# A change to a kernel

A Trainium2 kernel in Tile for eight cores. Each change is traced through the code before it is run; then its result is given, and at the end why.

## The inputs

From the reference program:

~~~python
D_MODEL = 1024
BATCH = 1
SEQ = 256
DEPTH = 1
HEAD_DIM = 128
H_DELTA = D_MODEL // HEAD_DIM
DK_DELTA = HEAD_DIM
DV_DELTA = HEAD_DIM
CONV_WIDTH = 4
CHUNK = 64
H_DIFF = D_MODEL // HEAD_DIM
DH_DIFF = HEAD_DIM // 2
DV_DIFF = HEAD_DIM
Q_BLOCK = 128
N_BUCKETS = 32
MAX_DISTANCE = 128
N_EXPERTS = 32
TOP_K = 4
D_FF = D_MODEL
SWIGLU_LIMIT = 7.0
SWIGLU_ALPHA = 1.702
EXPERT_BLOCK = 256
EPS = 1e-6
W_DELTA_QK = H_DELTA * DK_DELTA
W_DELTA_V = H_DELTA * DV_DELTA
W_DIFF_QK = H_DIFF * 2 * DH_DIFF
W_DIFF_V = H_DIFF * DV_DIFF
CONV_CH = 2 * W_DELTA_QK + W_DELTA_V
IN_SPLITS = (W_DELTA_QK, W_DELTA_QK, W_DELTA_V, W_DELTA_V, H_DELTA, H_DELTA,
             W_DIFF_QK, W_DIFF_QK, W_DIFF_V, D_MODEL, D_MODEL)
D_IN = sum(IN_SPLITS)
kernel_name = 'hybrid_gdn_diffattn_moe_block'
_drawn_inputs = setup_float32
def setup_float32(seed: int = 0) -> dict:
    key = jax.random.key(0)
    ks = jax.random.split(key, 24)
    def nrm(k, shape, scale):
        return scale * jax.random.normal(k, shape, jnp.float32)
    dt = jnp.exp(jax.random.uniform(ks[5], (DEPTH, H_DELTA), jnp.float32, math.log(1e-3), math.log(1e-1)))
    return {
        'x': nrm(ks[0], (BATCH, SEQ, D_MODEL), 1.0),
        'g_mix': 1.0 + nrm(ks[1], (DEPTH, D_MODEL), 0.02),
        'w_in': nrm(ks[2], (DEPTH, D_MODEL, D_IN), D_MODEL ** -0.5),
        'b_gate': nrm(ks[3], (DEPTH, 2, D_MODEL), 0.1),
        'conv_w': nrm(ks[4], (DEPTH, CONV_WIDTH, CONV_CH), CONV_WIDTH ** -0.5),
        'a_log': jnp.log(jax.random.uniform(ks[6], (DEPTH, H_DELTA), jnp.float32, 1.0, 16.0)),
        'dt_bias': dt + jnp.log(-jnp.expm1(-dt)),
        'g_delta_out': 1.0 + nrm(ks[7], (DEPTH, DV_DELTA), 0.02),
        'q_norm': 1.0 + nrm(ks[8], (DEPTH, DH_DIFF), 0.02),
        'k_norm': 1.0 + nrm(ks[9], (DEPTH, DH_DIFF), 0.02),
        'lambda_q1': nrm(ks[10], (DEPTH, DH_DIFF), 0.1),
        'lambda_k1': nrm(ks[11], (DEPTH, DH_DIFF), 0.1),
        'lambda_q2': nrm(ks[12], (DEPTH, DH_DIFF), 0.1),
        'lambda_k2': nrm(ks[13], (DEPTH, DH_DIFF), 0.1),
        'g_subln': 1.0 + nrm(ks[14], (DEPTH, DV_DIFF), 0.02),
        'rel_bias': nrm(ks[15], (N_BUCKETS, H_DIFF), 0.5),
        'w_o': nrm(ks[16], (DEPTH, D_MODEL, D_MODEL), D_MODEL ** -0.5),
        'g_ffn': 1.0 + nrm(ks[17], (DEPTH, D_MODEL), 0.02),
        'w_router': nrm(ks[18], (DEPTH, D_MODEL, N_EXPERTS), D_MODEL ** -0.5),
        'b_router': nrm(ks[19], (DEPTH, N_EXPERTS), 0.01),
        'w_up': nrm(ks[20], (DEPTH, N_EXPERTS, D_MODEL, 2 * D_FF), D_MODEL ** -0.5),
        'b_up': nrm(ks[21], (DEPTH, N_EXPERTS, 2 * D_FF), 0.02),
        'w_down': nrm(ks[22], (DEPTH, N_EXPERTS, D_FF, D_MODEL), D_FF ** -0.5),
        'b_down': nrm(ks[23], (DEPTH, N_EXPERTS, D_MODEL), 0.02),
    }
def setup_float32(seed=0):
    import zlib
    import numpy as np
    out = dict(_drawn_inputs(seed))
    spreads = {}
    factors = {'lambda_q1': 5.385, 'b_up': 5.65, 'b_down': 6.483, 'g_delta_out': 3.145}
    for name, (base, spread) in spreads.items():
        noise = np.random.default_rng([zlib.crc32(name.encode()), seed]).standard_normal(out[name].shape)
        drawn = base * np.exp(spread * noise) if base else spread * noise
        out[name] = __import__('jax').numpy.asarray(drawn.astype(out[name].dtype))
    for name, factor in factors.items():
        out[name] = (out[name] * factor).astype(out[name].dtype)
    return out
def setup_inputs():
    return {k: jnp.asarray(v).astype(jnp.bfloat16) for k, v in setup_float32(0).items()}
~~~

## The kernel

This version passes the check below. Parts that the changes do not touch are left out, as marked.

~~~python
from contextlib import ExitStack
import numpy as np
import ml_dtypes
import concourse.bass as bass
from concourse import mybir
BF = mybir.dt.bfloat16
HF = mybir.dt.float16
F32 = mybir.dt.float32
A = mybir.AluOpType
ACT = mybir.ActivationFunctionType
AX = mybir.AxisListType
ET = mybir.EngineType
EPS = 1e-6
ALL = [list(range(8))]
CAP = 64
def input_shard_spec():
    a = ("core_a", "core_b", "hbm")
    return {
        "w_up": (None, a, None, None),
        "w_down": (None, a, None, None),
        "b_up": (None, a, None),
        "b_down": (None, a, None),
        "w_o": (None, a, None),
        "a_log": (None, a),
        "dt_bias": (None, a),
        "rel_bias": (None, a),
    }
def _pack(cols):
    off, o = {}, 0
    for k, v in cols.items():
# ... lines 31 to 33 left out
def _consts():
# ... lines 35 to 37 left out
    keep["ones"] = np.ones((128, 128))
# ... lines 39 to 42 left out
    keep["iota"] = np.broadcast_to(np.arange(1, CAP + 1)[None, :], (128, CAP))
# ... lines 44 to 46 left out
    for n, s in enumerate([1, 2, 4, 8, 16, 32, 64]):
# ... lines 48 to 52 left out
    oh = np.zeros((32, 384), np.float32)
    for m in range(256):
        oh[bucket[255 - m], m] = 1
    s4 = np.zeros((4, 2, 4, CAP), np.float32)
    for k in range(4):
        s4[k, 0, k, :] = 1
        s4[k, 1, k, :] = 2
    bf = ml_dtypes.bfloat16
    return _pack(keep), _pack(mixc), oh.astype(bf), s4.reshape(4, 8 * CAP).astype(bf), np.eye(128).astype(np.float16)
def kernel(tc, ins, outs):
    nc = tc.nc
    V, S, T, G, SP = nc.vector, nc.scalar, nc.tensor, nc.gpsimd, nc.sync
    out = outs[0]
    (ck, koff), (cm, moff), coh, cs4, cid = _consts()
    h_k = nc.inline_tensor(ck, name="cst_k")
    h_m = nc.inline_tensor(cm, name="cst_m")
    h_oh = nc.inline_tensor(coh, name="cst_oh")
    h_s4 = nc.inline_tensor(cs4, name="cst_s4")
    h_id = nc.inline_tensor(cid, name="cst_id")
    pid = nc.partition_id()
    def dep(a, b):
        tc.add_manual_dep(
            a.ins, b.ins.name,
            mybir.DependencyInfo(mybir.DependencyClass.Sync, mybir.DependencyReason.DATA), reason="order")
    with ExitStack() as st:
        cp = st.enter_context(tc.sbuf_pool(name="cp", bufs=1))
        wp = st.enter_context(tc.sbuf_pool(name="wp", bufs=28))
        cur = [cp]
        ps = st.enter_context(tc.psum_pool(name="ps", bufs=1))
        def sb(shape, dt, name, tag=None, bufs=None):
            return cur[0].tile(shape, dt, name=name, tag=tag or name, bufs=bufs)
        def big(shape, dt, name):
            return wp.tile(shape, dt, name=name, tag="w")
        def bank(shape, dt, name, tag="b", bufs=8):
            return ps.tile(shape, dt, name=name, tag=tag, bufs=bufs)
        CK = sb([128, ck.shape[1]], HF, "CK")
        ident = sb([128, 128], HF, "ident")
        identb = sb([128, 128], BF, "identb")
        xo = sb([32, 1024], BF, "xo")
        bup = sb([4, 2048], BF, "bup")
        bdn = sb([4, 1024], BF, "bdn")
        s4 = sb([4, 8, CAP], BF, "s4")
        rowT = sb([128, 40], F32, "rowT")
# ... lines 96 to 99 left out
        hrow = hrowf[:].bitcast(BF)
        wrg = sb([128, 8, 32], F32, "wrg")
        br = sb([32, 32], BF, "br")
        mst = ExitStack()
        cur[0] = mst.enter_context(tc.sbuf_pool(name="mx", bufs=1))
        def ckc(n):
            a, b = koff[n]
            return CK[:, a:b]
        CM = sb([128, cm.shape[1]], HF, "CM")
        def cc(n):
            a, b = moff[n]
# ... lines 111 to 117 stand in the diff
        w3 = ins["w_in"][0].rearrange("(k p) c -> p k c", p=128)
        wba = sb([128, 8, 16], BF, "wba")
        cw = ins["conv_w"][0]
        chain = []
        def load_wi(i):
            d = SP.dma_start(out=wi[i], in_=w3[:, :, bass.ds(pid * 128 + offs[i], 128)])
# ... lines 124 to 173 stand in the diff
            src = ins["w_up"][0, e].rearrange("(h k p) c -> h p k c", p=128, k=4)
            for pr in range(2):
                for kh in range(2):
                    for b in range(2):
                        c = pr * 2 + b
                        w = wp.tile([128, 4, 512], BF, name=f"wu{e}_{c}_{kh}", tag="w")
                        d = SP.dma_start(out=w[:], in_=src[kh][:, :, c * 512:(c + 1) * 512])
                        dep(d, chain[-3])
                        chain.append(d)
                        wu[e][c][kh] = w
            for c in range(4):
                w = wp.tile([128, 2, 1024], BF, name=f"wd{e}_{c}", tag="w")
                d = SP.dma_start(out=w[:], in_=ins["w_down"][0, e, c * 256:(c + 1) * 256, :].rearrange("(k p) c -> p k c", p=128))
                dep(d, chain[-3])
                chain.append(d)
                wd[e][c] = w
        bulk(0)
# ... lines 191 to 197 stand in the diff
        qkg = sb([128, 2], F32, "qkg")
        hT = sb([128, 8, 256], HF, "hT", tag="x4", bufs=2)
        ss = sb([128, 2], F32, "ss")
        rs = sb([128, 2], F32, "rs")
        rsd = sb([128, 2, 128], F32, "rsd")
        rsb = sb([128, 256], F32, "rsb")
        jk = sb([128, 1024], BF, "jk", tag="f2", bufs=3)
        G1 = sb([128, 256], F32, "G1")
        G2 = sb([128, 256], F32, "G2")
        def sig(e):
            S.activation(e, e, ACT.Exp, scale=-1.0)
            S.activation(e, e, ACT.Ln, bias=1.0)
            S.activation(e, e, ACT.Exp, scale=-1.0)
        def rsq(dst, src, scale):
            S.activation(dst, src, ACT.Ln, bias=epsT[:, 0:1], scale=scale)
            S.activation(dst, dst, ACT.Exp, scale=-0.5)
        def proj(dst, i, ks=range(8)):
            for k in ks:
                T.matmul(dst, lhsT=wi[i][:, k, :], rhs=hT[:, k, :], start=(k == 0), stop=(k == 7))
        sh = {}
        idf = sb([128, 128], F32, "idf")
        def conv(g):
            pc = bank([128, 256], F32, f"pc{g}")
            for j in range(4):
# ... lines 222 to 256 stand in the diff
            T.matmul(pkq[:, 0:2, :], lhsT=kn[:, 0:128], rhs=qn[:], start=True, stop=True)
            T.matmul(pkq[:, 2, :], lhsT=kn[:, 128:256], rhs=qn[:, 128:256], start=True, stop=True)
            yield
# ... lines 260 to 266 stand in the diff
            V.tensor_tensor(xpad[:, 2, 3:259], pj[:], rsb[:], A.mult)
            pc = conv(2)
            yield
# ... lines 270 to 281 stand in the diff
            for t in range(2):
                T.transpose(out=pv[:, t, :], in_=sv[:, t * 128:(t + 1) * 128], identity=ident[:])
            T.transpose(out=pv[:, 2, :], in_=sh["AT"][:, 1, :], identity=ident[:])
            yield
# ... lines 286 to 297 stand in the diff
            T.transpose(out=pr[:, 0:8], in_=rows[:], identity=identb[0:8, 0:8])
            V.tensor_copy(rowT[:, 0:8], pr[:, 0:8])
            pT = [bank([128, 4, 256], BF, f"pT{kk}") for kk in range(2)]
            for t in range(2):
                for k in range(8):
                    T.transpose(out=pT[k // 4][:, k % 4, t * 128:(t + 1) * 128], in_=x_sb[:, t, k * 128:(k + 1) * 128], identity=identb[:])
            for t in range(2):
                S.activation(jk[:], x_sb[:, t, :], ACT.Square, accum_out=ss[:, t:t + 1])
            for k in range(8):
                gk = rowT[:, k:k + 1]
                if k not in (3, 6):
                    V.tensor_scalar(hT[:, k, :], pT[k // 4][:, k % 4, :], gk, None, A.mult)
                else:
                    S.activation(hT[:, k, :], pT[k // 4][:, k % 4, :], ACT.Copy, scale=gk)
# ... lines 312 to 314 left out
            pj = bank([128, 256], F32, "pjk")
            proj(pj[:], 0)
# ... lines 317 to 343 stand in the diff
            sh["kn"] = kn_t
            kn = kn_t
# ... lines 346 to 351 stand in the diff
            ATm = sb([128, 7, 2, 128], HF, "ATm")
            for n in range(2):
                V.tensor_tensor(ATm[:, n], AT[:, 0:3:2, :], cc(f"m{n}").unsqueeze(1).to_broadcast([128, 2, 128]), A.mult)
            for n in range(3, 7):
                G.tensor_tensor(ATm[:, n], AT[:, 0:3:2, :], cc(f"m{n}").unsqueeze(1).to_broadcast([128, 2, 128]), A.mult)
            TTc, Tc = [None, None], [None, None]
            def ev(c, dst, src):
                if c == 0:
                    V.tensor_copy(dst, src)
                else:
                    S.copy(dst, src)
            for c in range(2):
                pP = bank([128, 128], F32, f"pP0{c}")
                T.matmul(pP[:], lhsT=ident[:], rhs=ident[:], start=True, stop=False)
                T.matmul(pP[:], lhsT=ATm[:, 0, c, :], rhs=ident[:], start=False, stop=True)
                TTc[c] = sb([128, 128], HF, f"TT0{c}", tag=f"TT{c}", bufs=2)
                V.tensor_tensor(TTc[c][:], ident[:], ATm[:, 0, c, :], A.add)
                Tc[c] = sb([128, 128], HF, f"T0{c}", tag=f"T{c}", bufs=2)
                ev(c, Tc[c][:], pP[:])
            V.tensor_tensor(ATm[:, 2], AT[:, 0:3:2, :], cc("m2").unsqueeze(1).to_broadcast([128, 2, 128]), A.mult)
            sh["AT"] = AT
            for n in range(1, 7):
                IP = [None, None]
                for c in range(2):
                    pP = bank([128, 128], F32, f"pP{n}{c}")
                    T.matmul(pP[:], lhsT=ident[:], rhs=ident[:], start=True, stop=False)
                    T.matmul(pP[:], lhsT=ATm[:, n, c, :], rhs=Tc[c][:], start=False, stop=True)
                    IP[c] = sb([128, 128], HF, f"IP{n}{c}", tag=f"IP{c}", bufs=2)
                    ev(c, IP[c][:], pP[:])
                yield
                for c in range(2):
                    p2 = bank([128, 2, 128], F32, f"pT{n}{c}")
                    if n < 6:
                        T.matmul(p2[:, 0, :], lhsT=TTc[c][:], rhs=IP[c][:], start=True, stop=True)
                        Tc[c] = sb([128, 128], HF, f"T{n}{c}", tag=f"T{c}", bufs=2)
                    T.matmul(p2[:, 1, :], lhsT=IP[c][:], rhs=TTc[c][:], start=True, stop=True)
                    TTc[c] = sb([128, 128], HF, f"TT{n}{c}", tag=f"TT{c}", bufs=2)
# ... lines 389 to 392 left out
            v2, nA, QKT = sh["v2"], sh["nA"], sh["QKT"]
            ww = sb([128, 2, 128], HF, "ww")
            BT = sb([128, 128], HF, "BT")
# ... lines 396 to 398 left out
            S.copy(BT[:], pw1[:, 1, :])
# ... lines 400 to 409 left out
            so = sb([128, 256], BF, "so")
            S.activation(so[:], po[:], ACT.Square)
            og1 = sb([128, 256], F32, "og1")
# ... lines 413 to 420 stand in the diff
            mixT = sb([128, 256], HF, "mixT")
            V.tensor_tensor(mixT[:], og1[:], sh["od"][:], A.add)
            part = sb([128, 2, 1024], HF, "part", tag="x4", bufs=2)
            for t in range(2):
                for h in range(2):
                    px = bank([128, 512], F32, f"px{t}{h}")
                    T.matmul(px[:], lhsT=mixT[:, t * 128:(t + 1) * 128], rhs=wo[:, h * 512:(h + 1) * 512], start=True, stop=True)
                    if h == 0:
                        V.tensor_copy(part[:, t, h * 512:(h + 1) * 512], px[:])
                    else:
                        S.copy(part[:, t, h * 512:(h + 1) * 512], px[:])
            sh["part"] = part
        def decay():
            V.tensor_copy(trif[:, 0:128], cc("tri"))
            pba = bank([128, 2, 16], F32, "pba")
# ... lines 436 to 441 stand in the diff
            beta = sb([128, 2], F32, "beta")
            av = sb([128, 2], F32, "av")
# ... lines 444 to 447 left out
            V.tensor_copy(adf[:], adt[:])
            V.tensor_scalar(av[:], ba[:, :, 1], adf[:, 1:2], None, A.add)
            V.tensor_scalar(beta[:], ba[:, :, 0], -40.0, None, A.max)
            S.activation(ab[:], av[:], ACT.Abs)
            S.activation(ab[:], ab[:], ACT.Exp, scale=-1.0)
            S.activation(ea[:], adf[:, 0:1], ACT.Exp)
            S.activation(ab[:], ab[:], ACT.Ln, bias=1.0)
            V.scalar_tensor_tensor(gg[:], av[:], 0.0, ab[:], A.max, A.add)
            V.tensor_scalar(gg[:], gg[:], ea[:, 0:1], -1.0, A.mult, A.mult)
# ... lines 457 to 470 stand in the diff
            sh["E"] = E
            V.tensor_scalar(E[:, 0:2, :].rearrange("p a b -> p (a b)"), pg[:, 0:256], gcc[:, 0:1], 0.0, A.subtract, A.min)
            V.tensor_scalar(E[:, 2, :], pg[:, 128:256], gcc[:, 1:2], 0.0, A.subtract, A.min)
            S.activation(E[:], E[:], ACT.Exp)
            yield
            V.scalar_tensor_tensor(E[:, 0, :], E[:, 0, :], beta[:, 0:1], cc("tri"), A.mult, A.mult)
# ... lines 477 to 483 stand in the diff
            V.tensor_copy(fb[:], pf[:])
            V.memset(fb[:, 256:384], -60000.0)
            fd = nc.dram_tensor("fd_scratch", [1, 384], HF)
            fw = G.dma_start(out=fd[:, :], in_=fb[:])
# ... lines 488 to 507 stand in the diff
            T.matmul(pnd[:], lhsT=cc("bd"), rhs=sqd[:], start=True, stop=True)
            yield
# ... lines 510 to 515 stand in the diff
            pvd = bank([128, 2, 128], F32, "pvd")
            for t in range(2):
# ... lines 518 to 521 left out
            vd = sb([128, 2, 128], HF, "vd")
            for t in range(2):
# ... lines 524 to 530 stand in the diff
                T.matmul(pS[:, 128:384], lhsT=cc("J"), rhs=Hk[:], start=False, stop=False)
                ms = slice(m * 64, m * 64 + 64)
                T.matmul(pS[:, 0:128], lhsT=qkd[ms, 0, 0:128], rhs=qkd[ms, 1, 0:128], start=False, stop=False)
                T.matmul(pS[:, 128:384], lhsT=qkd[ms, 0, 128:256], rhs=qkd[ms, 1, :], start=False, stop=True)
                for t, sl in enumerate([slice(0, 128), slice(128, 384)]):
                    V.tensor_reduce(mx[:, m, t:t + 1], pS[:, sl], AX.X, A.max, negate=True)
                yield
                for t, sl in enumerate([slice(0, 128), slice(128, 384)]):
                    S.activation(P1[:, m, sl], pS[:, sl], ACT.Exp, bias=mx[:, m, t:t + 1], accum_out=zs[:, m, t:t + 1])
# ... lines 540 to 543 left out
            V.tensor_tensor(lp[:], lmb[:, 0:2, :], lmb[:, 2:4, :], A.mult)
            V.tensor_reduce(ld[:], lp[:], AX.X, A.add)
            S.activation(ld[:], ld[:], ACT.Exp)
            V.tensor_scalar(nlam[:], ld[:, 0:1], ld[:, 1:2], 0.2, A.subtract, A.add)
# ... lines 548 to 550 left out
            at = sb([128, 384], HF, "at")
            for t, sl in enumerate([slice(0, 128), slice(128, 384)]):
                V.tensor_scalar(P1[:, 1, sl], P1[:, 1, sl], zs[:, 1, t:t + 1], None, A.mult)
                V.scalar_tensor_tensor(at[:, sl], P1[:, 0, sl], zs[:, 0, t:t + 1], P1[:, 1, sl], A.mult, A.add)
                yield
            pat = bank([128, 3, 128], HF, "pat")
            for i in range(3):
                T.transpose(out=pat[:, i, :], in_=at[:, i * 128:(i + 1) * 128], identity=ident[:])
            atT = sb([128, 3, 128], HF, "atT")
            S.copy(atT[:], pat[:])
# ... lines 561 to 563 left out
            T.matmul(pod[:, 128:256], lhsT=vd[:, 1, :], rhs=atT[:, 2, :], start=False, stop=True)
            sod = sb([128, 256], BF, "sod")
# ... lines 566 to 588 stand in the diff
                yield
            sig(sg[:])
# ... lines 591 to 617 stand in the diff
        recv = sb([128, 2, 1024], HF, "recv", tag="x4", bufs=2)
        with tc.collective(replica_groups=ALL, shared_outs=[recv[:]], sems=1) as c:
# ... lines 620 to 623 left out
        for k in range(8):
            T.matmul(pxt[:, k], lhsT=xo[:, k * 128:(k + 1) * 128], rhs=ident[0:32, 0:32], start=(k == 0), stop=False)
        for k in range(8):
            for t in range(2):
# ... lines 628 to 651 stand in the diff
        V.tensor_scalar(nm[:], mx8[:, 0:1], -1.0, None, A.mult)
        V.memset(mx8[:, 4:8], 3e38)
        lr = sb([32, 32], F32, "lr")
# ... lines 655 to 667 stand in the diff
            inc = c.remote_dma_broadcast_einops(hgf[:], hrowf[:], remote_sem=c.sems[0],
                                                repeat="R (t p) f -> S (R p) t f", sizes={"p": 16})
            c.wait_inc(c.sems[0], inc, acquire=[hgf[:]])
        mst.close()
        cur[0] = st.enter_context(tc.sbuf_pool(name="moe", bufs=1, reuse_waits="tile"))
        wl = sb([128, 2, 4], F32, "wl")
        for t in range(2):
            V.tensor_copy(wl[:, t, :], hgf[:, t, bass.ds(pid * 4 + 512, 4)])
# ... lines 676 to 678 left out
        T.matmul(ppos[:, 0, :], lhsT=ckc("su"), rhs=mk[:, 0, :], start=True, stop=True)
        T.matmul(ppos[:, 1, :], lhsT=ckc("ones"), rhs=mk[:, 0, :], start=True, stop=False)
        T.matmul(ppos[:, 1, :], lhsT=ckc("su"), rhs=mk[:, 1, :], start=False, stop=True)
        posm = sb([128, 2, 4], F32, "posm")
        V.scalar_tensor_tensor(posm[:], ppos[:], 1.0, mk[:], A.add, A.mult)
# ... lines 684 to 691 stand in the diff
            for t in range(2):
                T.matmul(pgx[:], lhsT=hg[:, t, k * 128:(k + 1) * 128], rhs=Pm[:, t], start=(t == 0), stop=(t == 1))
            gk = rowT[:, 20 + k:21 + k]
            if k % 2 == 0:
                V.tensor_scalar(xsT[:, k], pgx[:], gk, None, A.mult)
            else:
                S.activation(xsT[:, k], pgx[:], ACT.Copy, scale=gk)
        part2 = sb([128, 2, 1024], BF, "part2")
        PwT = sb([128, 4, 256], BF, "PwT")
        def combine_weights():
            for t in range(2):
                for e in range(4):
                    V.tensor_scalar(Pw[:, t, e], ckc("iota").unsqueeze(1).to_broadcast([128, 2, CAP]), posm[:, t, e:e + 1],
                                    wl[:, t, e:e + 1], A.is_equal, A.mult)
            pPw = bank([128, 4, 256], BF, "pPw")
            for e in range(4):
                for t in range(2):
                    T.transpose(out=pPw[:, e, t * 128:(t + 1) * 128], in_=Pw[:, t, e, :, :].rearrange("p a b -> p (a b)"), identity=identb[:])
# ... lines 710 to 726 stand in the diff
            ac = sb([128, 256], BF, f"ac{e}{pr}", tag="ac", bufs=2)
            V.tensor_scalar(gm[:], pu[:, 0::2], 7.0, None, A.min)
            S.activation(tg[:], gm[:], ACT.Tanh, scale=0.851)
            V.tensor_scalar(lc[:], pu[:, 1::2], -7.0, 7.0, A.max, A.min)
            V.scalar_tensor_tensor(lc[:], lc[:], 1.0, gm[:], A.add, A.mult)
            V.scalar_tensor_tensor(ac[:], tg[:], 1.0, lc[:], A.add, A.mult)
            acs[e, pr] = ac
        def tr(e, pr):
# ... lines 735 to 755 stand in the diff
                for b in range(2):
                    if e == 0:
                        acc[t][b] = bank([128, 512], F32, f"acc{t}{b}")
# ... lines 759 to 774 stand in the diff
            S.copy(part2[:, t, 512:1024], acc[t][1][:])
        recv2 = sb([128, 2, 1024], BF, "recv2")
# ... lines 777 to 782 left out
        for h in range(2):
            sl = slice(h * 512, (h + 1) * 512)
            pr2 = bank([32, 512], F32, f"pr2{h}")
            for t in range(2):
                T.matmul(pr2[:], lhsT=ckc(f"selr{t}"), rhs=recv2[:, t, sl], start=(t == 0), stop=(t == 1))
            V.tensor_tensor(orow[:, sl], pr2[:], x2r[:, sl], A.add)
# ... lines 789 to 792 left out
        for t in range(2):
            (SP if t == 0 else S).dma_start(out=out[0, t * 128:(t + 1) * 128, :], in_=og[:, t, :])
~~~

## The check

Each version is built for the chip and then run in the instruction-level simulator with its race detector on. The run must end, and the outputs must be finite and agree with the reference within bounds. A version can fail by a data race, a semaphore race, a deadlock, NaN or inf, wrong values, a read of memory that it has not written, or a refusal by the build. The simulator fills memory that was never written with NaN and refuses most reads of bytes that still belong to an earlier tile. Tile gives a tile its slot at its first write; tiles of one tag take their slots in the order in which the code first writes them, while other ready work may be reordered; a deadlock over slots is found when the kernel is built.

## Change 1, to the kernel above

~~~diff
--- before.py
+++ after.py
@@ -111,7 +111,7 @@
             return CM[:, a:b]
         x_sb = sb([128, 2, 1024], BF, "x_sb", tag="x4", bufs=2)
         rows = sb([8, 128], BF, "rows")
-        rowsB = sb([26, 128], BF, "rowsB")
+        rowsB = sb([14, 128], BF, "rowsB")
         wib = [big([128, 2, 8, 128], BF, f"wi{i}") for i in range(5)]
         wi = [wib[i // 2][:, i % 2] for i in range(9)]
         offs = [1024, 0, 2048, 5136, 4112, 6160, 3072, 7184, 8208]
@@ -124,50 +124,55 @@
             if len(chain) >= 3:
                 dep(d, chain[-3])
             chain.append(d)
+        rowsC = sb([12, 128], BF, "rowsC")
+        adt = sb([128, 2], BF, "adt")
+        lmb = sb([128, 4, 64], BF, "lmb")
+        rb = sb([32, 1], BF, "rb")
+        oh = sb([32, 384], BF, "oh")
+        wo = sb([128, 1024], BF, "wo")
+        wr = sb([128, 8, 32], BF, "wr")
         for t in range(2):
             SP.dma_start(out=x_sb[:, t, :], in_=ins["x"][0, t * 128:(t + 1) * 128, :])
         S.dma_start(out=ident[:], in_=h_id[:])
         S.dma_start(out=rows[0:8, :], in_=ins["g_mix"].rearrange("o (k c) -> (o k) c", k=8))
         S.preload_act_table_set("natural_log_exp_and_others")
         load_wi(0)
+        for g in (1, 0, 2):
+            G.dma_start(out=rowsC[4 * g:4 + 4 * g, :], in_=cw[:, bass.ds(pid * 128 + g * 1024, 128)])
         load_wi(1)
-        for g in (1, 0, 2):
-            G.dma_start(out=rowsB[4 * g:4 + 4 * g, :], in_=cw[:, bass.ds(pid * 128 + g * 1024, 128)])
-        G.dma_start(out=rowsB[12:20, :], in_=ins["g_ffn"].rearrange("o (k c) -> (o k) c", k=8))
+        SP.dma_start(out=wba[:], in_=w3[:, :, 4096:4112])
+        G.dma_start(out=adt[:, 0:1], in_=ins["a_log"][:, :].partition_broadcast(128)[:, 0, :])
+        G.dma_start(out=adt[:, 1:2], in_=ins["dt_bias"][:, :].partition_broadcast(128)[:, 0, :])
+        G.dma_start(out=CM[:], in_=h_m[:])
+        G.dma_start(out=rb[:], in_=ins["rel_bias"][:, :])
+        load_wi(3)
+        G.dma_start(out=oh[:], in_=h_oh[:])
         for i, n in enumerate(["q_norm", "k_norm"]):
             for m in range(2):
-                G.dma_start(out=rowsB[20 + i:21 + i, m * 64:(m + 1) * 64], in_=ins[n][:, :])
-        G.dma_start(out=rowsB[22:24, :], in_=ins["b_gate"][0, :, bass.ds(pid * 128, 128)])
-        G.dma_start(out=rowsB[24:25, :], in_=ins["g_delta_out"][:, :])
-        G.dma_start(out=rowsB[25:26, :], in_=ins["g_subln"][:, :])
-        G.dma_start(out=CM[:], in_=h_m[:])
-        G.dma_start(out=CK[:], in_=h_k[:])
+                G.dma_start(out=rowsB[8 + i:9 + i, m * 64:(m + 1) * 64], in_=ins[n][:, :])
+        load_wi(4)
+        SP.dma_start(out=rowsB[10:12, :], in_=ins["b_gate"][0, :, bass.ds(pid * 128, 128)])
+        SP.dma_start(out=rowsB[12:13, :], in_=ins["g_delta_out"][:, :])
         load_wi(2)
-        SP.dma_start(out=wba[:], in_=w3[:, :, 4096:4112])
-        for i in range(3, 9):
-            load_wi(i)
-        adt = sb([128, 2], BF, "adt")
-        G.dma_start(out=adt[:, 0:1], in_=ins["a_log"][:, :].partition_broadcast(128)[:, 0, :])
-        G.dma_start(out=adt[:, 1:2], in_=ins["dt_bias"][:, :].partition_broadcast(128)[:, 0, :])
-        lmb = sb([128, 4, 64], BF, "lmb")
-        rb = sb([32, 1], BF, "rb")
-        G.dma_start(out=rb[:], in_=ins["rel_bias"][:, :])
-        oh = sb([32, 384], BF, "oh")
-        G.dma_start(out=oh[:], in_=h_oh[:])
+        SP.dma_start(out=rowsB[13:14, :], in_=ins["g_subln"][:, :])
+        SP.dma_start(out=rowsB[0:8, :], in_=ins["g_ffn"].rearrange("o (k c) -> (o k) c", k=8))
+        load_wi(5)
         for i, n in enumerate(["lambda_q1", "lambda_q2", "lambda_k1", "lambda_k2"]):
-            G.dma_start(out=lmb[:, i, :], in_=ins[n][:, :].partition_broadcast(128)[:, 0, :])
-        wo = sb([128, 1024], BF, "wo")
+            (G if i % 2 else SP).dma_start(out=lmb[:, i, :], in_=ins[n][:, :].partition_broadcast(128)[:, 0, :])
+        load_wi(6)
+        SP.dma_start(out=wr[:], in_=ins["w_router"][0].rearrange("(k p) e -> p k e", p=128))
+        load_wi(7)
+        for t in range(2):
+            SP.dma_start(out=xo[t * 16:(t + 1) * 16, :], in_=ins["x"][0, bass.ds(pid * 16 + t * 128, 16), :])
+        load_wi(8)
+        SP.dma_start(out=CK[:], in_=h_k[:])
         d = SP.dma_start(out=wo[:], in_=ins["w_o"][0])
         dep(d, chain[-3])
         chain.append(d)
-        for t in range(2):
-            G.dma_start(out=xo[t * 16:(t + 1) * 16, :], in_=ins["x"][0, bass.ds(pid * 16 + t * 128, 16), :])
-        wr = sb([128, 8, 32], BF, "wr")
-        G.dma_start(out=wr[:], in_=ins["w_router"][0].rearrange("(k p) e -> p k e", p=128))
-        G.dma_start(out=br[:], in_=ins["b_router"][:, :].partition_broadcast(32)[:, 0, :])
-        G.dma_start(out=bup[:], in_=ins["b_up"][0])
-        G.dma_start(out=bdn[:], in_=ins["b_down"][0])
-        G.dma_start(out=s4[:].rearrange("k a c -> k (a c)"), in_=h_s4[:])
+        SP.dma_start(out=br[:], in_=ins["b_router"][:, :].partition_broadcast(32)[:, 0, :])
+        SP.dma_start(out=bup[:], in_=ins["b_up"][0])
+        SP.dma_start(out=bdn[:], in_=ins["b_down"][0])
+        SP.dma_start(out=s4[:].rearrange("k a c -> k (a c)"), in_=h_s4[:])
         wu = [[[None] * 2 for _ in range(4)] for _ in range(4)]
         wd = [[None] * 4 for _ in range(4)]
         def bulk(e):
@@ -191,7 +196,7 @@
         bulk(1)
         trif = sb([128, 256], F32, "trif")
         epsT = sb([128, 1], F32, "epsT")
-        one1 = sb([1, 128], HF, "one1")
+        ones = sb([128, 128], HF, "ones")
         xpad = sb([128, 3, 260], HF, "xpad")
         ident2 = sb([128, 2, 128], HF, "ident2")
         dg = sb([128, 12, 128], HF, "dg")
@@ -222,35 +227,32 @@
                 T.matmul(pc[:], lhsT=dg[:, g * 4 + j, :], rhs=xpad[:, g, j:j + 256], start=(j == 0), stop=(j == 3))
             return pc
         def silu_a(g, pc):
-            th = sb([128, 256], F32, f"th{g}")
+            th = sb([128, 256], F32, f"th{g}", tag="th", bufs=2)
             V.tensor_scalar(th[:], pc[:], -40.0, None, A.max)
-            S.activation(th[:], th[:], ACT.Exp, scale=-1.0)
+            sig(th[:])
             sh[f"th{g}"] = th
         def l2(src, dst, n):
             sq = sb([128, 256], BF, f"sq{n}")
             S.activation(sq[:], src[:], ACT.Square)
             pn = bank([128, 256], F32, f"pn{n}")
-            T.matmul(pn[:], lhsT=ckc("ones"), rhs=sq[:], start=True, stop=True)
-            yield
-            rn = sb([128, 256], F32, f"rn{n}")
+            T.matmul(pn[:], lhsT=ones[:], rhs=sq[:], start=True, stop=True)
+            yield
+            rn = sb([128, 256], F32, f"rn{n}", tag="rn", bufs=2)
             rsq(rn[:], pn[:], 1.0)
             yield
             V.tensor_tensor(dst[:], src[:], rn[:], A.mult)
-        def qv():
+        def qch():
             V.tensor_tensor(xpad[:, 0, 3:259], sh["pjq"][:], rsb[:], A.mult)
             pc = conv(0)
             yield
             silu_a(0, pc)
             yield
             th = sh["th0"]
-            S.activation(th[:], th[:], ACT.Ln, bias=1.0)
-            S.activation(th[:], th[:], ACT.Exp, scale=-1.0)
-            yield
             sq_ = sb([128, 256], F32, "sq_")
             V.tensor_tensor(sq_[:], th[:], pc[:], A.mult)
-            yield
             qn = sb([128, 256], HF, "qn")
             yield from l2(sq_, qn, "q")
+            sh["qn"] = qn
             yield
             pkq = bank([128, 3, 128], F32, "pkq")
             kn = sh["kn"]
@@ -260,7 +262,7 @@
             QKT = sb([128, 3, 128], HF, "QKT")
             V.scalar_tensor_tensor(QKT[:], pkq[:], 128 ** -0.5, sh["E"][:], A.mult, A.mult)
             sh["QKT"] = QKT
-            yield
+        def vch():
             pj = bank([128, 256], F32, "pjv")
             proj(pj[:], 2)
             yield
@@ -270,12 +272,11 @@
             silu_a(2, pc)
             yield
             th = sh["th2"]
-            S.activation(th[:], th[:], ACT.Ln, bias=1.0)
-            S.activation(th[:], th[:], ACT.Exp, scale=-1.0)
-            yield
             sv = sb([128, 256], HF, "sv")
             V.tensor_tensor(sv[:], th[:], pc[:], A.mult)
-            yield
+            sh["sv"] = sv
+        def vtr():
+            sv = sh["sv"]
             v2 = sb([128, 2, 128], HF, "v2")
             nA = sb([128, 128], HF, "nA")
             pv = bank([128, 3, 128], HF, "pv")
@@ -286,12 +287,11 @@
             V.tensor_copy(v2[:], pv[:, 0:2, :])
             S.activation(nA[:], pv[:, 2, :], ACT.Copy, scale=-1.0)
             sh["v2"], sh["nA"] = v2, nA
-            yield
         def main():
             V.memset(epsT[:], EPS)
             V.memset(trif[:, 128:256], 1.0)
             V.memset(xpad[:, :, 0:3], 0.0)
-            V.memset(one1[:], 1.0)
+            V.memset(ones[:], 1.0)
             V.tensor_copy(identb[:], ident[:])
             V.tensor_copy(idf[:], ident[:])
             pr = bank([128, 34], BF, "pr")
@@ -317,27 +317,26 @@
             prs = bank([128, 256], F32, "prs")
             T.matmul(prs[:], lhsT=trif[:, 128:256], rhs=rsd[:].rearrange("p a b -> p (a b)"), start=True, stop=True)
             S.copy(rsb[:], prs[:])
+            prC = bank([128, 12], BF, "prC")
+            T.transpose(out=prC[:], in_=rowsC[:], identity=identb[0:12, 0:12])
+            V.tensor_copy(rowT[:, 8:20], prC[:])
+            for j in (4, 5, 6, 7):
+                V.tensor_scalar(dg[:, j, :], ident[:], rowT[:, 8 + j:9 + j], None, A.mult)
+            V.tensor_tensor(xpad[:, 1, 3:259], pj[:], rsb[:], A.mult)
             pjq = bank([128, 256], F32, "pjq")
             proj(pjq[:], 1)
             sh["pjq"] = pjq
-            V.tensor_tensor(xpad[:, 1, 3:259], pj[:], rsb[:], A.mult)
-            prB = bank([128, 26], BF, "prB")
-            T.transpose(out=prB[:], in_=rowsB[:], identity=identb[0:26, 0:26])
-            V.tensor_copy(rowT[:, 8:34], prB[:])
-            for j in (4, 5, 6, 7):
+            pc = conv(1)
+            yield
+            for j in (0, 1, 2, 3):
                 V.tensor_scalar(dg[:, j, :], ident[:], rowT[:, 8 + j:9 + j], None, A.mult)
-            for j in (0, 1, 2, 3, 8, 9, 10, 11):
+            for j in (8, 9, 10, 11):
                 G.tensor_scalar(dg[:, j, :], ident[:], rowT[:, 8 + j:9 + j], None, A.mult)
+            silu_a(1, pc)
+            yield
+            S_ = sh["th1"]
             sk = sb([128, 256], F32, "sk")
-            pc = conv(1)
-            silu_a(1, pc)
-            yield
-            S_ = sh["th1"]
-            S.activation(S_[:], S_[:], ACT.Ln, bias=1.0)
-            S.activation(S_[:], S_[:], ACT.Exp, scale=-1.0)
-            yield
             V.tensor_tensor(sk[:], S_[:], pc[:], A.mult)
-            yield
             kn_t = sb([128, 256], HF, "kn_t")
             for _ in l2(sk, kn_t, "k"):
                 yield
@@ -346,6 +345,7 @@
             pkk = bank([128, 3, 128], F32, "pkk")
             T.matmul(pkk[:, 0:2, :], lhsT=kn[:, 0:128], rhs=kn[:], start=True, stop=True)
             T.matmul(pkk[:, 2, :], lhsT=kn[:, 128:256], rhs=kn[:, 128:256], start=True, stop=True)
+            yield
             E = sh["E"]
             AT = sb([128, 3, 128], HF, "AT")
             V.tensor_tensor(AT[:], pkk[:], E[:], A.mult)
@@ -413,8 +413,8 @@
             V.tensor_tensor(og1[:], po[:], G1[:], A.mult)
             yield
             pno = bank([128, 256], F32, "pno")
-            T.matmul(pno[:], lhsT=ckc("ones"), rhs=so[:], start=True, stop=True)
-            rno = sb([128, 256], F32, "rno")
+            T.matmul(pno[:], lhsT=ones[:], rhs=so[:], start=True, stop=True)
+            rno = sb([128, 256], F32, "rno", tag="rn", bufs=2)
             rsq(rno[:], pno[:], 1.0 / 128)
             yield
             V.tensor_tensor(og1[:], og1[:], rno[:], A.mult)
@@ -436,6 +436,7 @@
             for t in range(2):
                 for k in range(8):
                     T.matmul(pba[:, t, :], lhsT=hT[:, k, t * 128:(t + 1) * 128], rhs=wba[:, k, :], start=(k == 0), stop=(k == 7))
+            yield
             ba = sb([128, 2, 2], F32, "ba")
             for t in range(2):
                 V.tensor_scalar(ba[:, t, :].unsqueeze(2), pba[:, t].rearrange("p (b h) -> p b h", b=2)[:, :, bass.ds(pid, 1)], rs[:, t:t + 1], None, A.mult)
@@ -457,14 +458,15 @@
             gb2 = sb([128, 2, 128], F32, "gb2")
             for t in range(2):
                 V.tensor_copy(gb2[:, t, :], gg[:, t:t + 1].to_broadcast([128, 128]))
-            yield
             sig(beta[:])
+            yield
             pg = bank([128, 258], F32, "pg")
             T.matmul(pg[:, 0:256], lhsT=gb2[:, 0, :], rhs=trif[:], start=True, stop=False)
             T.matmul(pg[:, 128:256], lhsT=gb2[:, 1, :], rhs=trif[:, 0:128], start=False, stop=False)
             T.matmul(pg[:, 256:257], lhsT=trif[:, 0:128], rhs=gg[:, 0:1], start=False, stop=False)
             T.matmul(pg[:, 257:258], lhsT=trif[:, 128:256], rhs=gg[:, 0:1], start=False, stop=False)
             T.matmul(pg[:, 257:258], lhsT=trif[:, 0:128], rhs=gg[:, 1:2], start=False, stop=True)
+            yield
             gcc = sb([128, 2], F32, "gcc")
             V.tensor_copy(gcc[:], pg[:, 256:258])
             E = sb([128, 3, 128], F32, "E")
@@ -477,7 +479,16 @@
             V.tensor_scalar(E[:, 1, :], E[:, 1, :], beta[:, 0:1], None, A.mult)
             V.scalar_tensor_tensor(E[:, 2, :], E[:, 2, :], beta[:, 1:2], cc("tri"), A.mult, A.mult)
             yield
-        def side():
+        gs8 = sb([128, 1], F32, "gs8")
+        def rowprep():
+            prB = bank([128, 14], BF, "prB")
+            T.transpose(out=prB[:], in_=rowsB[:], identity=identb[0:14, 0:14])
+            V.tensor_copy(rowT[:, 20:34], prB[:])
+            V.tensor_scalar(qkg[:, 0:1], rowT[:, 28:29], 0.125, None, A.mult)
+            V.tensor_copy(qkg[:, 1:2], rowT[:, 29:30])
+            V.tensor_scalar(gs8[:], rowT[:, 33:34], 0.8, None, A.mult)
+            yield
+        def bias():
             pf = bank([1, 384], F32, "pf")
             T.matmul(pf[:], lhsT=rb[:], rhs=oh[:], start=True, stop=True)
             fb = sb([1, 384], HF, "fb")
@@ -488,20 +499,16 @@
             Hk = sb([128, 256], HF, "Hk")
             fr = G.dma_start(out=Hk[:], in_=bass.AP(fd, 0, [[1, 128], [1, 256]]))
             dep(fr, fw)
-            V.tensor_scalar(qkg[:, 0:1], rowT[:, 28:29], 0.125, None, A.mult)
-            V.tensor_copy(qkg[:, 1:2], rowT[:, 29:30])
-            gs8 = sb([128, 1], F32, "gs8")
-            V.tensor_scalar(gs8[:], rowT[:, 33:34], 0.8, None, A.mult)
-            yield
+            sh["Hk"] = Hk
+            yield
+        def diff():
             qkd = sb([128, 2, 256], HF, "qkd")
             qks = sb([128, 2, 256], F32, "qks", tag="f2", bufs=3)
-            for i, slot in enumerate([4, 3]):
+            for i, slot in ((1, 3), (0, 4)):
                 pd = bank([128, 256], F32, f"pd{i}")
-                proj(pd[:], slot, range(0, 4))
+                proj(pd[:], slot)
                 yield
-                proj(pd[:], slot, range(4, 8))
                 V.tensor_tensor(qks[:, i, :], pd[:], rsb[:], A.mult)
-                yield
             sqd = sb([128, 2, 256], BF, "sqd")
             S.activation(sqd[:], qks[:], ACT.Square)
             pnd = bank([128, 2, 256], F32, "pnd")
@@ -510,6 +517,7 @@
             rnd = sb([128, 2, 256], F32, "rnd", tag="f2", bufs=3)
             rsq(rnd[:], pnd[:], 1.0 / 64)
             yield
+            Hk = sh["Hk"]
             for i in range(2):
                 V.scalar_tensor_tensor(qkd[:, i, :], qks[:, i, :], qkg[:, i:i + 1], rnd[:, i, :], A.mult, A.mult)
             yield
@@ -524,7 +532,7 @@
                 S.activation(vd[:, t, :], pvd[:, t, :], ACT.Copy, scale=rs[:, t:t + 1])
             mx = sb([128, 2, 2], F32, "mx")
             zs = sb([128, 2, 2], F32, "zs")
-            P1 = sb([128, 2, 384], F32, "P1", tag="s3")
+            P1 = sb([128, 2, 384], F32, "P1")
             for m in range(2):
                 pS = bank([128, 384], F32, f"pS{m}")
                 T.matmul(pS[:, 0:128], lhsT=cc("J"), rhs=Hk[:, 128:256], start=True, stop=False)
@@ -566,23 +574,24 @@
             S.activation(sod[:], pod[:], ACT.Square)
             yield
             pnod = bank([128, 256], F32, "pnod")
-            T.matmul(pnod[:], lhsT=ckc("ones"), rhs=sod[:], start=True, stop=True)
+            T.matmul(pnod[:], lhsT=ones[:], rhs=sod[:], start=True, stop=True)
             od = sb([128, 256], F32, "od")
-            rod = sb([128, 256], F32, "rod")
+            rod = sb([128, 256], F32, "rod", tag="rn", bufs=2)
             rsq(rod[:], pnod[:], 1.0 / 128)
             V.tensor_tensor(od[:], pod[:], rod[:], A.mult)
+            V.tensor_tensor(od[:], od[:], G2[:], A.mult)
             sh["od"] = od
             yield
+        def gates():
             za = sb([128, 256], F32, "za")
-            sg = sb([128, 3, 256], F32, "sg", tag="s3")
+            sg = sb([128, 3, 256], F32, "sg")
             for q in range(3):
                 pz = bank([128, 256], F32, f"pz{q}")
-                proj(pz[:], 6 + q, range(0, 4))
+                proj(pz[:], 6 + q)
                 yield
-                proj(pz[:], 6 + q, range(4, 8))
                 if q == 0:
                     V.tensor_tensor(za[:], pz[:], rsb[:], A.mult)
-                    V.tensor_scalar(sg[:, 0, :], za[:], -40.0, None, A.max)
+                    G.tensor_scalar(sg[:, 0, :], za[:], -40.0, None, A.max)
                 else:
                     V.tensor_tensor(sg[:, q, :], pz[:], rsb[:], A.mult)
                     V.tensor_scalar(sg[:, q, :], sg[:, q, :], rowT[:, 29 + q:30 + q], -40.0, A.add, A.max)
@@ -591,27 +600,28 @@
             yield
             V.scalar_tensor_tensor(za[:], za[:], rowT[:, 32:33], sg[:, 0, :], A.mult, A.mult)
             V.tensor_tensor(G1[:], za[:], sg[:, 1, :], A.mult)
-            V.scalar_tensor_tensor(od[:], od[:], gs8[:, 0:1], sg[:, 2, :], A.mult, A.mult)
+            V.tensor_scalar(G2[:], sg[:, 2, :], gs8[:, 0:1], None, A.mult)
             yield
         with tc.manual_schedule(engines={ET.PE, ET.DVE, ET.Activation}):
-            m, dcy, sd, qq = main(), decay(), side(), qv()
-            next(m)
-            for _ in range(3):
-                next(dcy)
-                next(m)
-            next(qq)
-            for _ in dcy:
-                pass
-            next(m)
-            next(qq)
-            next(sd)
-            import itertools
-            fill = itertools.chain(qq, sd)
+            m = main()
+            ch = {"d": decay(), "q": qch(), "v": vch(), "t": vtr(), "r": rowprep(), "b": bias(), "f": diff(), "g": gates()}
+            def run(seq):
+                for c in seq:
+                    if c == "m":
+                        next(m, None)
+                    else:
+                        next(ch[c], "end")
+            run("m" "d" "q" "m" "d" "q" "m" "d" "b" "f" "m" "d" "q" "d" "f" "m" "q" "d" "r" "f")
+            run("m" "v" "q")
+            rest = ["q", "qfv", "fv", "fv", "ft", "ftg", "fg", "fg", "fg", "fg", "fg", "fg", "fg", "f", "f", "f", "f"]
+            for c in rest:
+                run("m")
+                run(c)
+            for k, g in ch.items():
+                for _ in g:
+                    print("LEFT", k)
             for _ in m:
-                for _ in range(3):
-                    next(fill, None)
-            for _ in fill:
-                raise AssertionError("side work left")
+                print("LEFT m")
         part = sh["part"]
         bulk(2)
         G.tensor_tensor(wrg[:], wr[:], rowT[:, 20:28].unsqueeze(2).to_broadcast([128, 8, 32]), A.mult)
@@ -628,24 +638,25 @@
                 T.matmul(pxt[:, k, t, :], lhsT=recv[:, t, k * 128:(k + 1) * 128], rhs=ckc("sel16"), start=False, stop=(k == 7 and t == 1))
         x2T = sb([128, 8, 32], F32, "x2T")
         V.tensor_copy(x2T[:], pxt[:].rearrange("p k t q -> p k (t q)"))
-        ssr = sb([32, 2], F32, "ssr")
-        jr = sb([32, 1024], BF, "jr", tag="f2", bufs=3)
+        sqx = sb([128, 8, 32], BF, "sqx")
+        S.activation(sqx[:], x2T[:], ACT.Square)
+        plg = bank([32, 64], F32, "plg")
+        for k in range(8):
+            T.matmul(plg[:, 0:32], lhsT=x2T[:, k, :], rhs=wrg[:, k, :], start=(k == 0), stop=(k == 7))
+        pss = bank([32, 2], F32, "pss")
+        for k in range(8):
+            T.matmul(pss[:, 0:1], lhsT=sqx[:, k, :], rhs=ones[:, 0:1], start=(k == 0), stop=(k == 7))
+        rr = sb([32, 1], F32, "rr")
+        S.activation(rr[:], pss[:, 0:1], ACT.Ln, bias=epsT[0:32, 0:1], scale=1.0 / 1024)
+        S.activation(rr[:], rr[:], ACT.Exp, scale=-0.5)
         pxr = [bank([32, 512], F32, f"pxr{h}") for h in range(2)]
         for h in range(2):
             sl = slice(h * 512, (h + 1) * 512)
             T.matmul(pxr[h][:], lhsT=ident[0:32, 0:32], rhs=xo[:, sl], start=True, stop=False)
             for t in range(2):
                 T.matmul(pxr[h][:], lhsT=ckc(f"selr{t}"), rhs=recv[:, t, sl], start=False, stop=(t == 1))
-            S.activation(jr[:, sl], pxr[h][:], ACT.Square, accum_out=ssr[:, h:h + 1])
-        rr = sb([32, 1], F32, "rr")
-        V.tensor_scalar(rr[:], ssr[:, 0:1], ssr[:, 1:2], 1.0 / 1024, A.add, A.mult)
-        S.activation(rr[:], rr[:], ACT.Ln, bias=epsT[0:32, 0:1])
-        S.activation(rr[:], rr[:], ACT.Exp, scale=-0.5)
-        plg = bank([32, 32], F32, "plg")
-        for k in range(8):
-            T.matmul(plg[:], lhsT=x2T[:, k, :], rhs=wrg[:, k, :], start=(k == 0), stop=(k == 7))
         lg = sb([32, 32], F32, "lg")
-        V.scalar_tensor_tensor(lg[:], plg[:], rr[:, 0:1], br[:], A.mult, A.add)
+        V.scalar_tensor_tensor(lg[:], plg[:, 0:32], rr[:, 0:1], br[:], A.mult, A.add)
         mx8 = sb([32, 8], F32, "mx8")
         V.max(mx8[:], lg[:])
         nm = sb([32, 1], F32, "nm")
@@ -655,13 +666,13 @@
         V.match_replace(lr[:], mx8[:], lg[:], -3e38)
         ex = sb([32, 32], F32, "ex")
         S.activation(ex[:], lg[:], ACT.Exp, bias=nm[:, 0:1])
-        S.activation(hrow[:, 512:1024], pxr[1][:], ACT.Copy, scale=rr[:, 0:1])
+        for h in range(2):
+            S.activation(hrow[:, h * 512:(h + 1) * 512], pxr[h][:], ACT.Copy, scale=rr[:, 0:1])
         V.tensor_tensor(lr[:], lr[:], lg[:], A.not_equal)
         esum = sb([32, 1], F32, "esum")
         V.scalar_tensor_tensor(ex[:], ex[:], 1.0, lr[:], A.mult, A.mult, accum_out=esum[:])
         V.reciprocal(esum[:], esum[:])
         V.tensor_scalar(hrowf[:, 512:544], ex[:], esum[:, 0:1], None, A.mult)
-        V.tensor_scalar(hrow[:, 0:512], pxr[0][:], rr[:, 0:1], None, A.mult)
         for h in range(2):
             V.tensor_copy(x2r[:, h * 512:(h + 1) * 512], pxr[h][:])
         with tc.collective(replica_groups=ALL, shared_outs=[hgf[:]], sems=1) as c:
@@ -684,8 +695,8 @@
         Pm = sb([128, 2, 4, CAP], BF, "Pm")
         Pw = sb([128, 2, 4, 2, CAP], BF, "Pw")
         for t in range(2):
-            for e in range(4):
-                V.tensor_scalar(Pm[:, t, e, :], ckc("iota"), posm[:, t, e:e + 1], None, A.is_equal)
+            V.tensor_tensor(Pm[:, t], ckc("iota").unsqueeze(1).to_broadcast([128, 4, CAP]),
+                            posm[:, t, :].unsqueeze(2).to_broadcast([128, 4, CAP]), A.is_equal)
         xsT = sb([128, 8, 4, CAP], BF, "xsT")
         for k in range(8):
             pgx = bank([128, 4 * CAP], F32, f"pgx{k}")
@@ -710,17 +721,22 @@
             S.copy(PwT[:], pPw[:])
         acc = [[None] * 2 for _ in range(2)]
         actT, acs, yes = {}, {}, {}
-        def up(e, pr):
-            if pr == 0:
-                actT[e] = sb([128, 4, 128], BF, f"actT{e}", tag="actT", bufs=2)
-            pu = bank([128, 512], F32, f"pu{e}{pr}")
-            for b in range(2):
-                cb = pr * 2 + b
-                T.matmul(pu[b * 64:b * 64 + 64, :], lhsT=s4[:, e, :], rhs=bup[:, cb * 512:(cb + 1) * 512], start=True, stop=False)
-            for k in range(8):
+        pus, pys = {}, {}
+        def up_mm(e, pr, ks):
+            if ks[0] == 0:
+                if pr == 0:
+                    actT[e] = sb([128, 4, 128], BF, f"actT{e}", tag="actT", bufs=2)
+                pus[e, pr] = bank([128, 512], F32, f"pu{e}{pr}")
+                for b in range(2):
+                    cb = pr * 2 + b
+                    T.matmul(pus[e, pr][b * 64:b * 64 + 64, :], lhsT=s4[:, e, :], rhs=bup[:, cb * 512:(cb + 1) * 512], start=True, stop=False)
+            pu = pus[e, pr]
+            for k in ks:
                 for b in range(2):
                     T.matmul(pu[b * 64:b * 64 + 64, :], lhsT=xsT[:, k, e, :], rhs=wu[e][pr * 2 + b][k // 4][:, k % 4, :],
                              start=False, stop=(k == 7))
+        def up_el(e, pr):
+            pu = pus[e, pr]
             gm = sb([128, 256], F32, f"gm{e}{pr}", tag="gm", bufs=2)
             lc = sb([128, 256], F32, f"lc{e}{pr}", tag="lc", bufs=2)
             tg = sb([128, 256], F32, f"tg{e}{pr}", tag="tg", bufs=2)
@@ -735,21 +751,22 @@
             pat = bank([128, 2, 128], BF, f"paT{e}{pr}")
             for j in range(2):
                 T.transpose(out=pat[:, j, :], in_=acs[e, pr][:, j * 128:(j + 1) * 128], identity=identb[:])
-            V.tensor_copy(actT[e][:, pr * 2:pr * 2 + 2, :], pat[:])
-        def down(e):
-            py = bank([128, 512], F32, f"py{e}")
-            for b in range(2):
-                T.matmul(py[b * 64:b * 64 + 64, :], lhsT=s4[:, 4 + e, :], rhs=bdn[:, b * 512:(b + 1) * 512], start=True, stop=False)
-            for kt in range(8):
+            S.copy(actT[e][:, pr * 2:pr * 2 + 2, :], pat[:])
+        def down(e, kts):
+            if kts[0] == 0:
+                pys[e] = bank([128, 512], F32, f"py{e}")
+                for b in range(2):
+                    T.matmul(pys[e][b * 64:b * 64 + 64, :], lhsT=s4[:, 4 + e, :], rhs=bdn[:, b * 512:(b + 1) * 512], start=True, stop=False)
+            py = pys[e]
+            for kt in kts:
                 pr, hh, j = kt // 4, (kt // 2) % 2, kt % 2
-                if kt == 4:
-                    tr(e, 1)
                 for b in range(2):
                     T.matmul(py[b * 64:b * 64 + 64, :], lhsT=actT[e][:, pr * 2 + j, hh * 64:hh * 64 + 64],
                              rhs=wd[e][kt // 2][:, kt % 2, b * 512:(b + 1) * 512], start=False, stop=(kt == 7))
-            ye = sb([128, 512], BF, f"ye{e}", tag="ye", bufs=2)
-            S.activation(ye[:], py[:], ACT.Copy, scale=0.5)
-            yes[e] = ye
+            if kts[-1] == 7:
+                ye = sb([128, 512], BF, f"ye{e}", tag="ye", bufs=2)
+                S.activation(ye[:], py[:], ACT.Copy, scale=0.5)
+                yes[e] = ye
         acc = [[None] * 2 for _ in range(2)]
         def comb(e):
             for t in range(2):
@@ -759,16 +776,27 @@
                     T.matmul(acc[t][b][:], lhsT=PwT[b * 64:b * 64 + 64, e, t * 128:(t + 1) * 128], rhs=yes[e][b * 64:b * 64 + 64, :],
                              start=(e == 0), stop=(e == 3))
         with tc.manual_schedule(engines={ET.PE, ET.DVE, ET.Activation}):
+            lo, hi = range(0, 4), range(4, 8)
             for e in range(4):
-                up(e, 0)
+                up_mm(e, 0, lo)
                 if e == 0:
                     combine_weights()
                     bulk(3)
                 else:
+                    tr(e - 1, 1)
+                up_mm(e, 0, hi)
+                up_el(e, 0)
+                if e:
+                    down(e - 1, hi)
+                up_mm(e, 1, lo)
+                tr(e, 0)
+                if e:
                     comb(e - 1)
-                up(e, 1)
-                tr(e, 0)
-                down(e)
+                up_mm(e, 1, hi)
+                up_el(e, 1)
+                down(e, lo)
+            tr(3, 1)
+            down(3, hi)
             comb(3)
         for t in range(2):
             V.tensor_copy(part2[:, t, 0:512], acc[t][0][:])
~~~

### Trace

1. The hunks in order.
- `rowsB` shrinks from 26 to 14 rows, and `rowsC` [12,128] takes the conv rows. Input DMAs are reordered and partly moved from GpSimd to SP.
- `one1` becomes `ones` [128,128].
- `silu_a` calls `sig`, with tag "th" at two slots. `l2` uses `ones`, with tag "rn" at two slots.
- `qv` splits into `qch`, `vch` and `vtr`.
- `main`: new `prC` bank into `rowT[:, 8:20]`. `conv(1)` comes before the first yield, and the other `dg` diagonals after it.
- `decay` gains yields. `side` splits into `rowprep`, `bias`, `diff` and `gates`. `P1` and `sg` get their own tags.
- The driver becomes `run(...)` strings plus `rest`.
- Router: `sqx`, `plg` [32,64], `pss` [32,2]; `jr` and `ssr` go. Both halves of `hrow` now come from ScalarE.
- `Pm` is built by `tensor_tensor`.
- Expert loop: `up_mm`, `up_el`, split `down`, and `tr` evacuated by ScalarE.

2. Row indices. New `rowsB` rows 0-7 (g_ffn) go to `rowT` 20-27, rows 8-9 (norms) to 28-29, rows 10-11 (b_gate) to 30-31, row 12 to 32 and row 13 to 33. Readers use 20+k, 28:29, 29:30, 29+q for q=1,2 (30, 31), 32:33 and 33:34. `rowsC[4*g+j]` goes to `rowT` 8+4g+j, and `dg[:, j]` reads `8 + j`. All 26 rows are covered.

3. Weight loads. The order is 0,1,3,4,2,5,6,7,8, so all nine are loaded. First writes of the pairs are wib0, wib1, wib2, wib3, wib4. The `chain[-3]` dependences point backwards. The 29th "w" tile (5+12+12=29 over 28 slots) needs wib0, whose readers are `proj(...,0)` and `proj(...,1)`, both in main's first step. No cycle there.

4. Generator order. The driver starts `run("m" "d" "q" "m" "d" "q" "m" "d" "b" "f" ...)`, that is m, d, q, m, d, q, m, d, b, f.
- First m: `next(m)` runs to the first printed yield. It writes `rowT[:, 8:20]`, then `for j in (4, 5, 6, 7): V.tensor_scalar(dg[:, j, :], ...)`, then `xpad[:, 1, 3:259]`, `proj(pjq[:], 1)`, `sh["pjq"] = pjq`, `pc = conv(1)`, `yield`. With g=1, `conv` reads `dg[:, 4..7]`, all four just written. Good.
- First d: `trif`, `pba` and its matmuls, then yield. No `dg` access is printed.
- First q: `V.tensor_tensor(xpad[:, 0, 3:259], sh["pjq"][:], rsb[:], A.mult)`, then `pc = conv(0)`, then yield. The key `pjq` exists and `rsb` is written.

5. Does `conv(0)` find its diagonals written? It issues `T.matmul(pc[:], lhsT=dg[:, g * 4 + j, :], ...)` with g=0, so it reads `dg[:, 0]`, `[:, 1]`, `[:, 2]`, `[:, 3]`. Their only printed writer is `for j in (0, 1, 2, 3): V.tensor_scalar(dg[:, j, :], ident[:], ...)`, which stands after main's first `yield`. It is issued by the second m, after the first q. Before the change this loop ran well before `conv(0)`; now it runs after.

6. Could a dependence rescue the order? A tracked dependence goes from the earlier access in code to the later one. Here the earlier one is the PE read and the later one the DVE write, so the edge makes the write wait for the read. PE and DVE are also both in `manual_schedule`, so the matmul keeps its place. Nothing places the write first.

7. Could left-out lines fill these bytes? Lines 312 to 314 sit in main's first step. The revised code still writes all twelve diagonals in its three printed loops: 4-7, 0-3 and 8-11. A hidden yield in 312-314 would only end the first step sooner, and then `sh["pjq"]` would be missing at the first q. That does not repair the order. The tile itself has a slot, since `dg[:, 4]` was written, so its bytes 0 to 1023 per partition are part of a live tile but unwritten. The consumer is a real matmul whose result feeds `th0`, `qn` and `QKT`, so it reaches the output.

8. The other conv. `conv(2)` runs in `vch` step 2, in `rest`, after GpSimd's `for j in (8, 9, 10, 11)` in the second m. It closes.

9. Other cross-generator keys.
- `kn` is set in the fifth m (conv, silu, pn, rsq, then kn and pkk). The sixth q, which is the first in `rest`, reads it after seven m's. It closes.
- `E` is set in the fourth d of six, and the sixth m reads it. It closes.
- `Hk` is set by b, before the fifth f.
- `qkg` and `gs8` come from r before their readers.
- `sh["AT"]` is set before `vtr` starts in `rest`.

10. Slots. "th" is written as th1 (m2), th0 (q2), th2 (in `rest`). th1's last read is `sk` in m3, so th2 finds a slot. "f2" now has three tiles for three slots. "x4": `part` takes the slot of `x_sb`, whose readers are in step one. Main's first step writes pr, pT0, pT1, pjk, prs, prC, pjq and pc1, eight banks, so there is no wait among them.

11. Router. `pss[:, 0:1]` sums `sqx[:, k, :]` against `ones[:, 0:1]` over eight k, giving the row sum of squares. Only column 0 is written and only column 0 is read, and `plg[:, 0:32]` likewise. Banks in use are pxt, plg, pss, pxr0 and pxr1, five. Row order (t, q) matches `pxr`. It is correct.

12. `Pm`: inputs `iota` (1 to 64, exact in fp16) and `posm` (fp32), both in SBUF starting at partition 0, so the Trainium skill's vector-engine warning on differing quadrants does not apply.

13. Experts. From e=1 the live banks are four acc plus one pu, one py and one paT, seven. `ac` slots: ac(1,0) needs `tr(0,0)`, and ac(1,1) needs `tr(0,1)`, both issued before. `actT[0]` ends at `down(0, hi)`, `ye0` at `comb(0)`. `pu` starts its groups in partitions 0-63 and 64-127, which by the Trainium skill's PSUM page are different quadrants, so neither start clears the other's bits.

14. Space: "th" -1 KiB, "rn" -2 KiB, P1/sg split +3 KiB, `rowsC` +256 B, `sqx` +512 B. That is under 1 KiB of growth, and no total can be formed.

15. Weighing. The rest closes on the printed lines. The one fault is certain on every schedule: the first q's `conv(0)` reads `dg[:, 0:4]` before the second m writes it. The bytes were never written and hold the simulator's NaN fill, so the forecast is a read of unwritten memory, met early. It may also be reported as NaN on the way, which ranks second.

Verdict before the run: it reads memory that it has not written, or goes out of bounds (chance of passing: 4 in 100).

### Result

The version read memory that it had not written, or went out of bounds.

~~~text
concourse.bass_interp.WorkerFailure: Worker process crashed during simulation: 1 (exit code 1), 2 (exit code 1), 3 (exit code 1), 4 (exit code 1), 5 (exit code 1), 6 (exit code 1), 7 (exit code 1), 8 (exit code 1)
Worker 1 raised RuntimeError: Attempt to read data for sbuf tensor dg_240 (id: 64) accessed memory that's uninitialized
(The other workers' errors are in this exception's `raised`, and on stderr.)
~~~

## Trying a fix

Step 5 found this: `dg_240` in the message is the tile `dg`, and the uninitialized bytes are its blocks 0 to 3, which `conv(0)` reads in the first `q`. The repair issues their loop before main's first `yield`, so the driver's order can stay.

~~~diff
--- before.py
+++ after.py
@@ -328,7 +328,7 @@
             sh["pjq"] = pjq
             pc = conv(1)
-            yield
             for j in (0, 1, 2, 3):
                 V.tensor_scalar(dg[:, j, :], ident[:], rowT[:, 8 + j:9 + j], None, A.mult)
+            yield
             for j in (8, 9, 10, 11):
                 G.tensor_scalar(dg[:, j, :], ident[:], rowT[:, 8 + j:9 + j], None, A.mult)
~~~

The four diagonals are now written in main's first step, before the first `q`, so Tile makes `conv(0)` wait for them. Their inputs `ident` and `rowT[:, 8:20]` are already written there, and no tile or bank is added. The remaining risk is a second early read, above all of `G1` or `G2`: they are written in the eighth step of `gates`, and left-out yields decide when their readers run. Chance of passing: 82 in 100.

The patched version passed the check.

The pass confirms that the loop's position was the fault and that the early read of `G1` or `G2` feared in the forecast does not occur; the patched version was not run on a chip. The patch cures the fault. It gives up only the issue of those four VectorE writes behind the first `d` and `q`. Running the second `m` before the first `q` would also have written them in time.

## Why change 1 failed

The deciding rule comes from the code: a generator's lines are issued only when `next` reaches them, and a write issued after a read can at most be made to wait for it. In the kernel before the change, these diagonals were written before `main`'s first `yield`, and `conv(0)` came after four `next(m)`.

A chip would be harmed too: it would use leftover SBUF bytes as the query convolution's weights (not run).

The trace in hindsight. Steps 4 and 5 decided it, and step 6 rightly excluded a rescue by dependence.

The recounts agree: 5+12+12=29 "w" tiles, 1,024 bytes for four diagonals, `E` set in the fourth of six `d`, the sixth `q` after seven `m`, and under 1 KiB of growth.

Step 7 rested partly on left-out lines, but the printed loops write all twelve diagonals. The result settles step 15's doubt: the checker reported the unwritten read, not NaN. The pass of the patched version shows that the remaining hunks, the eight-bank first step and the split expert loop among them, together meet the check; no run tested one of them alone.

To carry over. When a `yield` moves or generators are interleaved anew, list for each `next` the tile slices written so far and compare them, slice by slice, with what the next generator reads. A write to other slices of the same tile does not cover them.
